# A change to a kernel

A Trainium2 kernel in raw Bass. Each change is traced through the code before it is run; then its result is given, and at the end why.

## The inputs

From the reference program:

~~~python
D_MODEL = 1024
BATCH = 1
SEQ = 256
DEPTH = 2
D_MIX = D_MODEL
D_MLSTM = D_MIX // 2
D_SB = D_MIX - D_MLSTM
H_MLSTM = 4
DH_MLSTM = D_MLSTM // H_MLSTM
H_SB = 8
DH_SB = D_SB // H_SB
CONV_K = 4
MLSTM_CHUNK = 64
SB_BLOCK = 128
P_IN = 4 * D_MLSTM + 2 * H_MLSTM + 3 * D_SB
D_FF_DENSE = 2752
N_EXPERTS = 8
TOP_K = 2
D_FF_EXPERT = 3584
N_DENSE_LAYERS = (DEPTH + 1) // 2
N_MOE_LAYERS = DEPTH // 2
EPS = 1e-6
M_INIT = -1e30
kernel_name = 'hybrid_mlstm_stickbreak_moe'
_drawn_inputs = setup_inputs
def setup_inputs(seed: int = 0) -> dict:
    key = jax.random.key(seed)
    ks = jax.random.split(key, 20)
    f32 = jnp.float32
    nrm = lambda k, shape, fan_in: jax.random.normal(k, shape, f32) * (fan_in ** -0.5)
    return {
        'x': jax.random.normal(ks[0], (BATCH, SEQ, D_MODEL), f32),
        'norm_mix_g': 1.0 + 0.02 * jax.random.normal(ks[1], (DEPTH, D_MODEL), f32),
        'w_in': nrm(ks[2], (DEPTH, D_MODEL, P_IN), D_MODEL),
        'b_igate': 0.1 * jax.random.normal(ks[3], (DEPTH, H_MLSTM), f32),
        'b_fgate': 3.0 + 3.0 * jax.random.uniform(ks[4], (DEPTH, H_MLSTM), f32),
        'conv_w': nrm(ks[5], (DEPTH, CONV_K, 2 * D_MLSTM), CONV_K),
        'conv_b': 0.02 * jax.random.normal(ks[6], (DEPTH, 2 * D_MLSTM), f32),
        'g_mlstm': 1.0 + 0.02 * jax.random.normal(ks[7], (DEPTH, D_MLSTM), f32),
        'g_sb': 1.0 + 0.02 * jax.random.normal(ks[8], (DEPTH, D_SB), f32),
        'w_out': nrm(ks[9], (DEPTH, D_MIX, D_MODEL), D_MIX),
        'norm_ffn_g': 1.0 + 0.02 * jax.random.normal(ks[10], (DEPTH, D_MODEL), f32),
        'ffn_w_gate': nrm(ks[11], (N_DENSE_LAYERS, D_MODEL, D_FF_DENSE), D_MODEL),
        'ffn_w_up': nrm(ks[12], (N_DENSE_LAYERS, D_MODEL, D_FF_DENSE), D_MODEL),
        'ffn_w_down': nrm(ks[13], (N_DENSE_LAYERS, D_FF_DENSE, D_MODEL), D_FF_DENSE),
        'w_router': nrm(ks[14], (N_MOE_LAYERS, D_MODEL, N_EXPERTS), D_MODEL),
        'moe_w_gate': nrm(ks[15], (N_MOE_LAYERS, N_EXPERTS, D_MODEL, D_FF_EXPERT), D_MODEL),
        'moe_w_up': nrm(ks[16], (N_MOE_LAYERS, N_EXPERTS, D_MODEL, D_FF_EXPERT), D_MODEL),
        'moe_w_down': nrm(ks[17], (N_MOE_LAYERS, N_EXPERTS, D_FF_EXPERT, D_MODEL), D_FF_EXPERT),
        'norm_final_g': 1.0 + 0.02 * jax.random.normal(ks[18], (D_MODEL,), f32),
    }
def setup_inputs(seed=0):
    import zlib
    import numpy as np
    out = dict(_drawn_inputs(seed))
    spreads = {}
    factors = {'b_igate': 38.205,
     'conv_b': 3.439,
     'g_mlstm': 2.902,
     'norm_final_g': 8.381,
     'g_sb': 3.972,
     'norm_ffn_g': 3.289}
    for name, (base, spread) in spreads.items():
        noise = np.random.default_rng([zlib.crc32(name.encode()), seed]).standard_normal(out[name].shape)
        drawn = base * np.exp(spread * noise) if base else spread * noise
        out[name] = __import__('jax').numpy.asarray(drawn.astype(out[name].dtype))
    for name, factor in factors.items():
        out[name] = (out[name] * factor).astype(out[name].dtype)
    return out
~~~

## The kernel

This version passes the check below. Parts that the changes do not touch are left out, as marked.

~~~python
from contextlib import ExitStack
import concourse.bass as bass
from concourse import mybir
F32 = mybir.dt.float32
F32R = mybir.dt.float32r
BF16 = mybir.dt.bfloat16
I32 = mybir.dt.int32
ALU = mybir.AluOpType
ACT = mybir.ActivationFunctionType
AX = mybir.AxisListType
P = 128
TT = 2
D = 1024
KC = D // P
DEPTH = 2
HM, DHM = 4, 128
HS, DHS = 8, 64
CONV_K = 4
DM = HM * DHM
GATES = 4 * DM
SBC = GATES + 2 * HM
FG = HM * KC
# ... lines 23 to 25 left out
FB = 512
NEG = -1e30
EPS = 1e-6
NRAW = 6
NSPLIT = 3
PIECE = 2048
QS, KS, VS, QM, KM, VM, OM = range(7)
BLOCKS = 7
FIRST_COLUMN = [SBC, SBC + 512, SBC + 1024, 0, DM, 2 * DM, 3 * DM]
OUT_PIECES = (2, 3, 0, 1)
MIX_PIECES = 2 * BLOCKS + 4
DENSE_FULL = F_DENSE // FB
TAIL = F_DENSE - DENSE_FULL * FB
FFN_PIECES = 6 * DENSE_FULL + 3
EB = F_EXPERT // FB
JOB_PIECES = 6 * EB
MIX_BASE = [0, MIX_PIECES + FFN_PIECES]
FFN_BASE = MIX_PIECES
MOE_BASE = 2 * MIX_PIECES + FFN_PIECES
# ... lines 45 to 51 stand in the diff
def down_piece(f, half, blocks):
    return 8 + 6 * f + half if f < blocks - 1 else 6 * blocks - 2 + half
class Loop:
    def __init__(self):
        self.reg, self.per = None, {}
    def at(self, kind, value):
        return value if self.reg is None else self.reg * self.per[kind] + value
# ... lines 59 to 65 stand in the diff
    with ExitStack() as ctx:
        def sb(name, shape, dt=F32):
            return ctx.enter_context(nc.sbuf_tensor(name, shape, dt))
        def sem(name):
            return ctx.enter_context(nc.semaphore(name))
        raw = sb("raw", [P, NRAW, PIECE])
        whi = sb("whi", [P, NSPLIT, PIECE], F32R)
        wlo = sb("wlo", [P, NSPLIT, PIECE], F32R)
# ... lines 74 to 76 left out
        xT_hi = sb("xT_hi", [P, KC, TT * P], F32R)
        xT_lo = sb("xT_lo", [P, KC, TT * P], F32R)
# ... lines 79 to 86 left out
        more = sb("more", [P, 1664])
# ... lines 88 to 94 left out
        ident = sb("ident", [P, P])
# ... lines 96 to 110 left out
        convp = sb("convp", [P, KC, DEPTH * (CONV_K + 1)])
        wif = sb("wif", [P, DEPTH, 64])
        wif_hi = sb("wif_hi", [P, DEPTH, 64], F32R)
# ... lines 114 to 116 left out
        gT = sb("gT", [P, 2 * DEPTH, KC])
# ... lines 118 to 136 left out
        ps = ctx.enter_context(nc.psum_tensor("ps", [P, 8, 512], F32))
        qkp = scratch[:, 0:2080].rearrange("p (c t) -> p c t", c=8)
# ... lines 139 to 145 stand in the diff
        decay = pT = shift
        squares = more[:, P:P + 1024].rearrange("p (a t) -> p a t", a=2)
        unused = [v.rearrange("p (t d) -> p t d", t=TT) for v in
                  (scratch[:, 1536:1792], scratch[:, 1792:2048], more[:, 1152:1408], more[:, 1408:])]
        silu = scratch[:, 0:1024]
        prod = scratch[:, 1024:2048]
        slots = more[:, 0:TT * P].rearrange("p (a t) -> p a t", a=2)
# ... lines 153 to 155 left out
        diag = more[:, 1152:1152 + TT * P].rearrange("p (t n) -> p t n", t=TT)
        xT_f = qkc
        def later_keys(part, a):
            step = 768 * part + 384 * a + 256 + P
# ... lines 160 to 173 left out
        arrived = [sem(f"arrived{i}") for i in range(NRAW)]
        hi_ready = sem("hi_ready")
        lo_ready = sem("lo_ready")
        piece_used = sem("piece_used")
        x_in = [sem("x_in0"), sem("x_in1")]
# ... lines 179 to 187 stand in the diff
        hT_ready = sem("hT_ready")
        diag_ready = sem("diag_ready")
# ... lines 190 to 197 left out
        eps_ready = sem("eps_ready")
        consts = sem("consts")
# ... lines 200 to 207 stand in the diff
        h_ready = sem("h_ready")
        ssq_ready = sem("ssq_ready")
# ... lines 210 to 297 left out
        MIX_SEAM, FFN_SEAM, ROUTE_SEAM = (0, 2), 1, 3
        PER_JOB = {"piece": JOB_PIECES, "block": EB, "job": 1, "tile": TT, "half": 2, "stored": 16,
                   "part": 2 * TT}
        @block.sync
        def _(sp):
            loop = Loop()
            def load(i, parts):
                if loop.reg is not None or i >= NRAW:
                    sp.wait_ge(lo_ready, loop.at("piece", i - NRAW + 1))
                for place, src in parts:
                    sp.dma_start(place, src).then_inc(arrived[i % NRAW], 16)
            def cols(i, w, half, c0, n=FB):
                v = raw[:, i % NRAW, :].rearrange("p (k n) -> p k n", k=4)
                rows_ = w[half * 512:(half + 1) * 512, bass.ds(c0, n)]
                load(i, [(v, rows_.rearrange("(k p) n -> p k n", p=P))])
            def two_rows(i, w, r0):
                v = raw[:, i % NRAW, :].rearrange("p (k n) -> p k n", k=2)
                load(i, [(v, w[bass.ds(r0, 256), :].rearrange("(k p) n -> p k n", p=P))])
            def mixer(l):
# ... lines 317 to 334 stand in the diff
            for half in range(2):
                cols(n + half, wg, half, 0)
            for half in range(2):
                cols(n + 2 + half, wu, half, 0)
            with sp.Fori(0, DENSE_FULL - 1) as r:
                loop.reg, loop.per = r, {"piece": 6}
                for half in range(2):
                    cols(n + 4 + half, wg, half, (r + 1) * FB)
                for half in range(2):
                    cols(n + 6 + half, wu, half, (r + 1) * FB)
                for half in range(2):
                    two_rows(n + 8 + half, wd, r * FB + 256 * half)
            loop.reg = None
            n += 6 * DENSE_FULL - 2
            c0 = DENSE_FULL * FB
            for w in (wg, wu):
                v = raw[:, n % NRAW, 0:KC * TAIL].rearrange("p (k n) -> p k n", k=KC)
# ... lines 352 to 359 left out
            def job(e, next_rows=False):
# ... lines 361 to 363 left out
                for f in range(EB):
# ... lines 365 to 371 left out
                    if f == 3 and next_rows:
                        sp.wait_ge(x_sent, 16 * 2 * TT)
                        sp.wait_ge(xg_ps, loop.at("half", 2))
# ... lines 375 to 384 left out
            sp.wait_ge(table_ready, 1)
# ... lines 386 to 392 left out
            for t in range(TT):
                for c in range(2):
                    if c == 0:
                        sp.wait_ge(y_first, t + 1)
                    else:
                        sp.wait_ge(y_ready, Y_FINAL + t + 1)
                    cs = slice(512 * c, 512 * c + 512)
                    sp.dma_start(out[0, t * P:(t + 1) * P, cs], y[:, t, cs]).then_inc(stored, 16)
            sp.wait_ge(stored, 16 * 2 * TT)
        @block.gpsimd
        def _(pool):
# ... lines 404 to 411 left out
            pool.affine_select(out=ident[:], in_=ident[:], compare_op=ALU.not_equal, fill=1.0, base=0,
                               pattern=[[-1, P]], channel_multiplier=1).then_inc(ident_ready, 1)
# ... lines 414 to 441 left out
            pool.wait_ge(spare_ready, 1)
# ... lines 443 to 452 stand in the diff
            pool.dma_start(wr[:], w_router[0].rearrange("(k p) e -> p k e", p=P)).then_inc(small_in, 16)
# ... lines 454 to 545 left out
            of, names, back, part = (extra[:, i] for i in range(4))
            for r in range(EXTRA):
# ... lines 548 to 552 left out
                for t in range(TT):
                    table_op(pool.tensor_tensor(part, job_pos[:, t, 0:E], of, ALU.mult))
                    table_op(pool.tensor_tensor(part, part, back, ALU.add))
                    sum_of(job_pos[:, t, E + r:E + r + 1], part)
                    table_op(pool.tensor_tensor(part, job_w[:, t, 0:E], of, ALU.mult))
                    sum_of(job_w[:, t, E + r:E + r + 1], part)
# ... lines 559 to 562 left out
            for t in range(TT):
                for c in range(2):
                    pool.indirect_dma_start(
                        picked[t][c], None, o_by_slot,
# ... lines 567 to 573 stand in the diff
            done = [0]
            steps = [0]
# ... lines 576 to 579 left out
            def split(i):
                act.wait_ge(arrived[i % NRAW], arrival(i, loop))
                if loop.reg is not None or i >= NSPLIT:
                    act.wait_ge(piece_used, loop.at("piece", i - NSPLIT + 1))
                act.activation(whi[:, i % NSPLIT, :], raw[:, i % NRAW, :], ACT.Copy
                               ).then_inc(hi_ready, 1)
            def split_upto(i):
                while done[0] <= i:
                    split(done[0])
                    done[0] += 1
            def tables(name):
                act.preload_act_table_set(name)
            def square(u, m):
                c, t = m // TT, m % TT
                n = 3 * TT * u
                if u == 0:
                    act.wait_ge(x_in[t], 16)
                elif u < 4:
                    act.wait_ge(h_ready, 4 * (u - 1) + m + 1)
                elif m < 2 * TT - 1:
                    act.wait_ge(part_done[m], jobs)
                else:
                    act.wait_ge(job_done, jobs + 1)
                cs = slice(512 * c, 512 * c + 512)
                act.activation(y[:, t, cs], h[:, t, cs], ACT.Square, scale=D ** -0.5,
                               accum_out=ssq[:, 2 * t + c:2 * t + c + 1]).then_inc(ssq_ready, 1)
                if c == 0:
                    act.wait_ge(ssq_ready, n + 2 * t + 1)
                    act.activation(ssq_eps[:, t:t + 1], ssq[:, 2 * t:2 * t + 1], ACT.Identity,
                                   bias=eps[:]).then_inc(ssq_ready, 1)
            def root(u, t):
                act.wait_ge(ssq_ready, 3 * TT * u + 2 * TT + t + 1)
# ... lines 612 to 618 stand in the diff
                        act.wait_ge(piece_used, MIX_BASE[0] + MIX_PIECES)
                    act.activation(to[:, k, :], turned(s, half, c), ACT.Copy,
                                   scale=gT[:, s, k:k + 1]).then_inc(hT_hi_ready, 1)
            def rb_copy(s):
                act.wait_ge(rb_ps, s + 1)
                act.activation(rb[:], ps[:, 5, 0:256], ACT.Copy).then_inc(rb_ready, 1)
            def xT_copy_half(q, half, bank):
                for t in range(TT):
                    act.wait_ge(xT_ps, 2 * q + t + 1)
                    act.activation(xT_hi[:, 4 * half:4 * half + 4, t * P:(t + 1) * P],
                                   ps[:, bank + t, :].rearrange("p (c t) -> p c t", t=P), ACT.Copy
                                   ).then_inc(xT_hi_ready, 1)
            def seam(s):
                square(s, 0)
                square(s, 1)
                hT_copy(s, 0, xT_hi)
                square(s, 2)
                root(s, 0)
                square(s, 3)
                root(s, 1)
                hT_copy(s, 1, xT_hi)
# ... lines 640 to 664 stand in the diff
                split_upto(n + 2)
                def evacuate(b):
                    act.wait_ge(piece_used, n + 2 * b + 2)
                    bank = ps[:, 2 * (b % 2):2 * (b % 2) + 2, :]
                    if b == VM:
                        act.wait_ge(vm_ones, 1)
                    if b == VS and l == 0:
                        act.wait_ge(zero_rows, 16 * (E - 1))
                    act.wait_ge(rstd_ready, s + 1)
                    for t in range(TT):
                        if b == VM:
                            ins = act.activation(vm[:, t, :, 0:DHM],
                                                 bank[:, t, :].rearrange("p (h d) -> p h d", h=HM),
                                                 ACT.Copy, scale=rstd[:, t:t + 1])
                        else:
                            ins = act.activation((om if b == OM else vs)[:, t, :], bank[:, t, :],
                                                 ACT.Copy, scale=rstd[:, t:t + 1])
                        if t == 0:
                            ins.then_inc(act_step, 1)
                            steps[0] += 1
                    ins.then_inc(rows_out, 1)
# ... lines 686 to 690 left out
                def gate_columns():
                    act.wait_ge(gcol_ps, l + 1)
                    v = ps[:, 6, 64:80].rearrange("p (m t h) -> p m t h", m=2, t=TT)
                    act.activation(acol[:], v[:, 0], ACT.Copy).then_inc(gcol, 1)
                    act.activation(emcol[:], v[:, 1], ACT.Exp, scale=-1.0).then_inc(gcol, 1)
# ... lines 696 to 713 left out
                def soft(p):
# ... lines 715 to 718 left out
                    act.activation(zt[:], zt[:], ACT.Exp, scale=-1.0).then_inc(act_step, 1)
# ... lines 720 to 722 left out
                    if p < 3:
                        act.wait_ge(softp_ready, 4 * l + p + 1)
                        act.activation(soft_hi, softp[:], ACT.Copy).then_inc(soft_hi_ready, 1)
# ... lines 726 to 729 left out
                def pair_rows(p):
                    act.wait_ge(av_ps, 4 * l + p + 1)
                    c = 512 + p * P
                    act.activation(y[:, :, c:c + P], ps[:, 7, 0:256].rearrange(
                        "p (t d) -> p t d", t=TT), ACT.Copy).then_inc(av_out, 1)
# ... lines 735 to 750 stand in the diff
                        if i == 5:
                            gate_columns()
# ... lines 753 to 775 left out
                split_upto(n + 2 * BLOCKS + 2)
# ... lines 777 to 783 left out
                act.activation(msc[:, 3, :], msc[:, 2, :], ACT.Sqrt, scale=1.0 / DHM, bias=eps[:]
                               ).then_inc(mrms, 1)
                split_upto(n + 2 * BLOCKS + 3)
                xT_copy_half(q + 1, 0, 0)
                split_upto(n + 2 * BLOCKS + 4)
# ... lines 789 to 794 stand in the diff
            seam(FFN_SEAM)
            split_upto(FFN_BASE + 2)
# ... lines 797 to 800 left out
            def hid_high_dense(f, width=1024):
                act.wait_ge(prod_ready, loop.at("block", f + 1))
                act.activation(hid_hi[:, f % 2, 0:width], prod[:, 0:width], ACT.Copy
                               ).then_inc(hid_hi_ready, 1)
            n = FFN_BASE
            for i in range(4):
                if i == 1:
                    rb_copy(FFN_SEAM)
                split_upto(n + i + 3)
# ... lines 810 to 846 left out
            def gathered(o):
                for half in range(2):
                    act.wait_ge(xg_ps, loop.at("half", 2 * o + half + 1))
                    act.activation(xT_hi[:, 4 * half:4 * half + 4, 0:P],
                                   ps[:, 2 + half, :].rearrange("p (c t) -> p c t", t=P),
                                   ACT.Copy).then_inc(xg_hi_ready, 1)
            def scatter_matrix():
                act.wait_ge(scatT_ps, loop.at("job", 2 - E))
                act.activation(scatT[:], ps[:, 6, 0:256].rearrange("p (t c) -> p t c", t=TT),
                               ACT.Copy).then_inc(scatT_ready, 1)
# ... lines 857 to 901 left out
            def start_of_job(first=False):
                if first:
                    for k in range(KC):
                        if k % 2 == 0:
                            act.wait_ge((xg_first, xg_ps)[k // 2 % 2], k // 4 + 1)
                        act.activation(xT_hi[:, k, 0:P], first_rows(k), ACT.Copy,
                                       scale=gT[:, ROUTE_SEAM, k:k + 1]).then_inc(xg_first_hi, 1)
# ... lines 909 to 939 left out
        def _(dve):
            loop = Loop()
            done = [0]
# ... lines 943 to 947 left out
            def both(step):
# ... lines 949 to 952 left out
            def split(i):
                dve.wait_ge(hi_ready, loop.at("piece", i + 1))
                dve.tensor_tensor(wlo[:, i % NSPLIT, :], raw[:, i % NRAW, :],
                                  whi[:, i % NSPLIT, :].bitcast(F32), ALU.subtract).then_inc(lo_ready, 1)
            def split_upto(i):
                while done[0] <= i:
                    split(done[0])
                    done[0] += 1
# ... lines 961 to 976 left out
            def token_diagonal(s):
                reciprocals(s)
                for t in range(TT):
                    dve.tensor_scalar(diag[:, t, :], ident[:], rstd[:, t:t + 1], None, ALU.mult
                                      ).then_inc(diag_ready, 1)
            def hT_rest(s, half):
                for c in range(4):
                    k = 4 * half + c
                    if c % 2 == 0:
                        dve.wait_ge(hT_hi_ready, 8 * s + k + 2)
                    dve.scalar_tensor_tensor(xT_lo[:, k, :], turned(s, half, c), gT[:, s, k:k + 1],
                                             xT_hi[:, k, :].bitcast(F32), ALU.mult, ALU.subtract
                                             ).then_inc(hT_ready, 1)
            def seam(s, used, first_piece):
                add_rows(used, s)
                split_upto(first_piece + 1)
                hT_rest(s, 1)
                token_diagonal(s)
                split_upto(first_piece + 2)
            def xT_rest_half(q, half, bank):
                for t in range(TT):
                    dve.wait_ge(xT_hi_ready, 2 * q + t + 1)
                    v = slice(4 * half, 4 * half + 4), slice(t * P, (t + 1) * P)
                    dve.tensor_tensor(xT_lo[:, v[0], v[1]],
                                      ps[:, bank + t, :].rearrange("p (c t) -> p c t", t=P),
                                      xT_hi[:, v[0], v[1]].bitcast(F32), ALU.subtract
                                      ).then_inc(xT_ready, 1)
            def mixer(l):
                n, q, s = MIX_BASE[l], 2 * l, MIX_SEAM[l]
                if l:
                    dve.wait_ge(hid_ready, DENSE_FULL + 1)
# ... lines 1008 to 1033 stand in the diff
                    dve.wait_ge(piece_used, n + 2 * b + 2)
                    dve.wait_ge(rb_ready, s + 1)
                    bank = ps[:, 2 * (b % 2):2 * (b % 2) + 2, :].rearrange(
                        "p b (c t) -> p (b c) t", t=256)
                    if b == QS:
                        ins = dve.scalar_tensor_tensor(qsT[:], bank, DHS ** -0.5, token_scale(4),
                                                       ALU.mult, ALU.mult)
                    else:
                        g = b - QM
                        to = ksT[:] if b == KS else qkp[:, 4 * g:4 * g + 4, 3:259]
                        ins = dve.tensor_tensor(to, bank, token_scale(4), ALU.mult)
                    ins.then_inc(cols_out, 1)
                def convolve(g, part):
                    dve.wait_ge(cols_out, 4 * l + g + 3)
                    for tap in range(CONV_K):
# ... lines 1049 to 1066 left out
                def gate_inputs():
                    dve.wait_ge(grow_ps, l + 1)
                    dve.wait_ge(small_in, SMALL)
# ... lines 1070 to 1125 left out
                        dve.tensor_tensor(y[:, t, 512:], y[:, t, 512:], g[:, 512:], ALU.mult
                                          ).then_inc(y_ready, 1)
# ... lines 1128 to 1134 stand in the diff
                        if i == 2:
                            gate_inputs()
# ... lines 1137 to 1143 stand in the diff
                        if i % 2 == 0 and 4 <= i <= 10:
                            soft(i // 2 - 2)
                        if i in (8, 10):
                            split_upto(n + i + 3)
# ... lines 1148 to 1155 left out
                split_upto(n + 2 * BLOCKS + 2)
# ... lines 1157 to 1183 left out
            def add_rows(used, s):
                for m in range(4):
# ... lines 1186 to 1192 left out
                    part = h[:, t, 512 * c:512 * c + 512]
                    dve.tensor_tensor(part, part, ps[:, 4 + 2 * t + c, :], ALU.add).then_inc(h_ready, 1)
# ... lines 1195 to 1305 left out
            def add_job():
                dve.wait_ge(job_done, loop.at("job", 1))
                dve.wait_ge(picked_added, 4)
                for c in range(2):
                    for t in range(TT):
                        m = TT * c + t
                        dve.wait_ge(scat_ps, loop.at("part", m + 5 - 4 * E))
# ... lines 1313 to 1413 left out
        def _(pe):
            loop = Loop()
            def passes(acc, x_hi, x_lo, w_hi, w_lo, start, stop, weights_move):
                for m, (a, b) in enumerate(((x_hi, w_hi), (x_lo, w_hi), (x_hi, w_lo))):
                    lhs, rhs = (a, b) if weights_move else (b, a)
                    ins = pe.matmul(acc, lhs, rhs, start=start and m == 0, stop=stop and m == 2,
                                    skip_group_check=True)
                return ins
            def piece(i, k):
                pe.wait_ge(lo_ready, loop.at("piece", i + 1))
                return (whi[:, i % NSPLIT, :].rearrange("p (k n) -> p k n", k=k),
                        wlo[:, i % NSPLIT, :].rearrange("p (k n) -> p k n", k=k))
            def keep_busy(n, bank):
                for _ in range(n):
                    pe.matmul(ps[:, bank, 0:P], zero_b[:], zero_b[:], start=True, stop=True,
                              skip_group_check=True)
            def transpose_y(tiles, half, t, bank):
                pe.wait_ge(y_ready, tiles + t + 1)
                for c in range(4):
                    c0 = 512 * half + c * P
                    ins = pe.transpose(ps[:, bank + t, c * P:(c + 1) * P], y[:, t, c0:c0 + P],
# ... lines 1435 to 1444 stand in the diff
                    c0 = 512 * half + c * P
                    ins = pe.transpose(turned(s, half, c)[:, t * P:(t + 1) * P], h[:, t, c0:c0 + P],
# ... lines 1447 to 1469 stand in the diff
            def token_scales(s):
# ... lines 1471 to 1502 left out
            def columns_out(i, half, bank, between=None):
                hi, lo = piece(i, 4)
                for c in range(4):
                    acc = ps[:, bank + c // 2, 256 * (c % 2):256 * (c % 2) + 256]
                    for k in range(4):
                        kk = 4 * half + k
# ... lines 1509 to 1515 left out
            def tokens_out(i, half, bank, between=None):
                hi, lo = piece(i, 4)
                for t in range(TT):
                    s = slice(t * P, (t + 1) * P)
                    for k in range(4):
                        kk = 4 * half + k
# ... lines 1522 to 1527 left out
            def two_rows_out(i, hi_of, lo_of, first, last, chunks=(0, 1), tiles=(0, 1), seam=None):
                hi, lo = piece(i, 2)
                order = [(t, c) for t in tiles for c in range(2)]
                if last:
                    order = [(t, c) for c in range(2) for t in tiles]
                for m, (t, c) in enumerate(order):
                    s = slice(c * 512, (c + 1) * 512)
                    for kk in chunks:
                        ins = passes(ps[:, 4 + 2 * t + c, :], hi_of(kk, t), lo_of(kk, t),
                                     hi[:, kk, s], lo[:, kk, s], start=first and kk == 0,
                                     stop=last and kk == 1, weights_move=True)
# ... lines 1539 to 1541 left out
                        transpose_h(seam, 0, m - 1)
                if 1 in chunks and 1 in tiles:
# ... lines 1544 to 1553 stand in the diff
                    pe.wait_ge(wif_ready, 1)
                    for k in range(KC):
                        w = slice(HM * k, HM * k + FG + HM)
                        ins = passes(ps[0:FG + HM, 7, 0:256], xT_hi[:, k, :], xT_lo[:, k, :],
# ... lines 1558 to 1569 stand in the diff
                        for t in range(TT):
                            c = 64 + 8 * m + 4 * t
                            ins = pe.transpose(ps[:, 6, c:c + HM], rows[r][:, t * P:(t + 1) * P],
                                               ident[0:HM, 0:HM])
# ... lines 1574 to 1586 left out
                def head_values(hd):
# ... lines 1588 to 1592 left out
                    acc = ps[:, HEAD_BANK[hd], :]
# ... lines 1594 to 1630 left out
                for b in range(BLOCKS):
# ... lines 1632 to 1635 left out
                    elif b == KM:
# ... lines 1637 to 1639 left out
                    for half in range(2):
                        i = 2 * b + half
                        out_of = tokens_out if b in (VS, VM, OM) else columns_out
                        if b == 0:
                            first_columns_out(n + i, half, s)
# ... lines 1645 to 1655 stand in the diff
                            pair_values(i // 2 - 3)
                        if i % 2 == 0 and 4 <= i <= 10:
# ... lines 1658 to 1663 left out
                def out_rows(i, chunks=(0, 1), tiles=(0, 1)):
                    c0 = 2 * OUT_PIECES[i]
                    two_rows_out(n + 2 * BLOCKS + i,
                                 lambda kk, t: xT_hi[:, c0 + kk, t * P:(t + 1) * P],
                                 lambda kk, t: xT_lo[:, c0 + kk, t * P:(t + 1) * P],
# ... lines 1669 to 1690 left out
            pe.wait_ge(ident_ready, 1)
# ... lines 1692 to 1708 left out
            def down(i, f):
                pe.wait_ge(hid_ready, loop.at("block", f + 1))
                for half in range(2):
                    def part(v):
# ... lines 1713 to 1728 left out
            for m in range(2):
                pe.wait_ge((scaled, up_scaled)[m], DENSE_FULL)
                pe.wait_ge(lo_ready, n + 1)
                hi = whi[:, n % NSPLIT, 0:KC * TAIL].rearrange("p (k n) -> p k n", k=KC)
                lo = wlo[:, n % NSPLIT, 0:KC * TAIL].rearrange("p (k n) -> p k n", k=KC)
# ... lines 1734 to 1744 left out
            hi, lo = piece(n, 2)
            hv = [v[:, DENSE_FULL % 2, 0:512].rearrange("p (k t) -> p k t", k=2)
                  for v in (hid_hi, hid_lo)]
            for m in range(4):
# ... lines 1749 to 1751 left out
                for kk, k0 in ((0, 0), (1, 64)):
                    ins = passes(ps[:, 4 + 2 * t + c, :], hv[0][k0:, kk, ts], hv[1][k0:, kk, ts],
                                 hi[k0:, kk, cs], lo[k0:, kk, cs], start=False, stop=kk == 1,
                                 weights_move=True)
# ... lines 1756 to 1762 left out
            for half in range(2):
# ... lines 1764 to 1766 left out
                for k in range(4 * half, 4 * half + 4):
                    pe.wait_ge(hT_hi_ready, 8 * s + k + 1)
# ... lines 1769 to 1786 left out
            def gather(o, first=False):
# ... lines 1788 to 1791 left out
                for c in range(KC):
# ... lines 1793 to 1795 left out
                    to = first_rows(c) if first else ps[:, 2 + c // 4, P * (c % 4):P * (c % 4) + P]
# ... lines 1797 to 1807 left out
            def product(i, bank, gathering=None):
                for half in range(2):
                    if gathering is not None:
                        pe.wait_ge(xg_ready, loop.at("half", 2 * gathering + half + 1))
                    hi, lo = piece(n + i + half, 4)
                    for k in range(4):
                        kk = 4 * half + k
# ... lines 1815 to 1826 left out
            def down_piece_job(f, half):
                hi, lo = piece(n + down_piece(f, half, EB), 2)
                last = f == EB - 1 and half == 1
                order = [(kk, c) for kk in range(2) for c in range(2)]
                if last:
                    order = [(kk, c) for c in range(2) for kk in range(2)]
# ... lines 1833 to 1901 left out
def arrival(i, loop):
    last = FFN_BASE + FFN_PIECES - 1
    more = 16 if i >= last and (i - last) % NRAW == 0 else 0
    n = 16 * (i // NRAW + 1) + more
    return n if loop.reg is None else loop.reg * (16 * (loop.per["piece"] // NRAW)) + n
_INS = ['x', 'w_in', 'b_igate', 'b_fgate', 'conv_w', 'conv_b', 'g_mlstm', 'g_sb',
        'w_out', 'norm_ffn_g', 'ffn_w_gate', 'ffn_w_up', 'ffn_w_down', 'w_router', 'moe_w_gate',
        'moe_w_up', 'moe_w_down', 'norm_final_g']
def kernel(**inputs):
    import numpy as np
# ... lines 1912 to 1914 left out
    arrays, args = {}, []
    for name in _INS:
        a = np.ascontiguousarray(inputs[name])
        arrays[f"in_{name}_dram"] = a
        args.append(nc.dram_tensor(f"in_{name}_dram", a.shape, mybir.dt.from_np(a.dtype),
                                   kind="ExternalInput").ap())
    w = inputs["w_in"][:, :, GATES:SBC].reshape(DEPTH, KC, P, 2, HM).transpose(2, 0, 3, 1, 4)
    arrays["w_gates_dram"] = np.ascontiguousarray(w.reshape(P, DEPTH * 2 * FG))
    args.append(nc.dram_tensor("w_gates_dram", (P, DEPTH * 2 * FG), F32, kind="ExternalInput").ap())
# ... lines 1924 to 1929 stand in the diff
    return r.results[0]["out_dram"]
~~~

## The check

Each version is built for the chip and then run in the instruction-level simulator with its race detector on. The run must end, and the outputs must be finite and agree with the reference within bounds. A version can fail by a data race, a semaphore race, a deadlock, NaN or inf, wrong values, a read of memory that it has not written, or a refusal by the build. The simulator fills memory that was never written with NaN and refuses most reads of bytes that still belong to an earlier tile.

## Change 1, to the kernel above

~~~diff
--- before.py
+++ after.py
@@ -45,7 +45,7 @@
 EXTRA = 3
 HEAD_BANK = (4, 5, 0, 1)
 GATHER_BANK = (2, 3, 4, 6)
-BEFORE_X, BEFORE_PIECE, BEFORE_CHOICE, BEFORE_SLOTS = 30, 44, 36, 8
+BEFORE_X, BEFORE_CHOICE, BEFORE_SLOTS = 58, 36, 8
 JOBS = E + EXTRA
 def gate_piece(f, half):
     return half if f == 0 else 4 + 6 * (f - 1) + half
@@ -59,7 +59,7 @@
 DUMP = E * P
 def trunk(nc, x, w_in, b_igate, b_fgate, conv_w, conv_b, g_mlstm, g_sb, w_out,
           norm_ffn_g, ffn_w_gate, ffn_w_up, ffn_w_down, w_router, moe_w_gate, moe_w_up,
-          moe_w_down, norm_final_g, w_gates, g_columns, out):
+          moe_w_down, norm_final_g, w_gates, g_columns, x_columns, conv_columns, out):
     max_rows = nc.dram_tensor("max_rows", (DEPTH, HM, TT * P), F32, kind="Internal").ap()
     x_by_slot = nc.dram_tensor("x_by_slot", (DUMP + 2 * TT * P, D), F32, kind="Internal").ap()
     o_by_slot = nc.dram_tensor("o_by_slot", ((E - 1) * P, D), F32, kind="Internal").ap()
@@ -139,7 +139,6 @@
         no_keys = sticks[:, 0:P]
         soft_hi = sticks[:, P:P + 768].rearrange("p (b t) -> p b t", b=2)
         soft_lo = sticks[:, P + 768:].rearrange("p (b t) -> p b t", b=2)
-        convrow = more[0:10, P:P + 1024]
         zt = more[:, P:P + 768].rearrange("p (b t) -> p b t", b=2)
         softp = more[:, P + 768:].rearrange("p (b t) -> p b t", b=2)
         aT = zt
@@ -179,9 +178,13 @@
         small_in = sem("small_in")
         zero_ready = sem("zero_ready")
         ident_ready = sem("ident_ready")
-        first_half_in = sem("first_half_in")
+        xc_in = [sem("xc_in0"), sem("xc_in1"), sem("xc_in2")]
+        half_in = [sem("half_in0"), sem("half_in1")]
         first_hi = sem("first_hi")
         first_lo = sem("first_lo")
+        second_hi = sem("second_hi")
+        second_lo = sem("second_lo")
+        convp_in = sem("convp_in")
         gT_in = sem("gT_in")
         hT_ps = sem("hT_ps")
         hT_hi_ready = sem("hT_hi_ready")
@@ -200,8 +203,6 @@
         vm_ones = sem("vm_ones")
         wif_in = sem("wif_in")
         pool_step = sem("pool_step")
-        conv_ps = sem("conv_ps")
-        convp_ready = sem("convp_ready")
         wif_hi_ready = sem("wif_hi_ready")
         wif_ready = sem("wif_ready")
         sums_out = sem("sums_out")
@@ -317,18 +318,31 @@
                 n = MIX_BASE[l]
                 for b in range(BLOCKS):
                     for half in range(2):
-                        if (l, b, half) != (0, 0, 0):
+                        if (l, b) != (0, 0):
                             cols(n + 2 * b + half, w_in[l], half, FIRST_COLUMN[b])
+                        if (l, b, half) == (0, 1, 0):
+                            for t in range(TT):
+                                sp.dma_start(h[:, t, :], x[0, t * P:(t + 1) * P, :]
+                                             ).then_inc(x_in[t], 16)
                 for i in range(4):
                     two_rows(n + 2 * BLOCKS + i, w_out[l], 256 * OUT_PIECES[i])
-            for t in range(TT):
-                sp.dma_start(h[:, t, :], x[0, t * P:(t + 1) * P, :]).then_inc(x_in[t], 16)
-            sp.dma_start(raw[:, 0, 0:PIECE // 2].rearrange("p (k n) -> p k n", k=2),
-                         w_in[0][0:2 * P, FIRST_COLUMN[0]:FIRST_COLUMN[0] + FB]
-                         .rearrange("(k p) n -> p k n", p=P)).then_inc(first_half_in, 16)
-            sp.dma_start(raw[:, 0, PIECE // 2:].rearrange("p (k n) -> p k n", k=2),
-                         w_in[0][2 * P:4 * P, FIRST_COLUMN[0]:FIRST_COLUMN[0] + FB]
-                         .rearrange("(k p) n -> p k n", p=P)).then_inc(arrived[0], 16)
+            def first_columns(g, k0, k1):
+                sp.dma_start(xT_f[:, k0:k1, :],
+                             x_columns[:, TT * P * k0:TT * P * k1].rearrange("p (k t) -> p k t", t=TT * P)
+                             ).then_inc(xc_in[g], 16)
+            def first_rows_of(i, part, to):
+                sp.dma_start(raw[:, i, PIECE // 2 * part:PIECE // 2 * (part + 1)]
+                             .rearrange("p (k n) -> p k n", k=2),
+                             w_in[0][(4 * i + 2 * part) * P:(4 * i + 2 * part + 2) * P,
+                                     FIRST_COLUMN[0]:FIRST_COLUMN[0] + FB]
+                             .rearrange("(k p) n -> p k n", p=P)).then_inc(to, 16)
+            first_columns(0, 0, 2)
+            first_rows_of(0, 0, half_in[0])
+            first_columns(1, 2, 4)
+            first_rows_of(0, 1, arrived[0])
+            first_columns(2, 4, 8)
+            first_rows_of(1, 0, half_in[1])
+            first_rows_of(1, 1, arrived[1])
             mixer(0)
             n = FFN_BASE
             wg, wu, wd = ffn_w_gate[0], ffn_w_up[0], ffn_w_down[0]
@@ -443,10 +457,6 @@
             pool.tensor_copy(spare_row[:].rearrange("p t c -> p (t c)"), iota_i[:, 0:2 * TT]
                              ).then_inc(spare_ready, 1)
             for l in range(DEPTH):
-                r0 = l * (CONV_K + 1)
-                pool.dma_start(convrow[r0:r0 + CONV_K, :], conv_w[l]).then_inc(small_in, 16)
-                pool.dma_start(convrow[r0 + CONV_K:r0 + CONV_K + 1, :],
-                               conv_b[l:l + 1, :]).then_inc(small_in, 16)
                 for i, b in enumerate((b_igate, b_fgate)):
                     pool.dma_start(gbias[:, l, i:i + 1],
                                    b[l].rearrange("(h o) -> h o", o=1)).then_inc(small_in, 16)
@@ -567,7 +577,7 @@
                         bass.IndirectOffsetOnAxis(ap=slot_out[:, t, c:c + 1], axis=0)
                         ).then_inc(picked_in, 16)
         CONSTS = 11
-        SMALL = 16 * 9
+        SMALL = 16 * 5
         @block.scalar
         def _(act):
             loop = Loop()
@@ -612,7 +622,7 @@
                 act.activation(rms[:, t:t + 1], ssq[:, 2 * t + 1:2 * t + 2], ACT.Sqrt,
                                bias=ssq_eps[:, t:t + 1]).then_inc(rms_ready, 1)
             def hT_copy(s, half, to):
-                act.wait_ge(hT_ps, 4 * s + 2 * half + TT)
+                act.wait_ge(hT_ps, 4 * (s - 1) + 2 * half + TT)
                 for c in range(4):
                     k = 4 * half + c
                     if s == FFN_SEAM and k == 2 * OUT_PIECES[3]:
@@ -640,25 +650,38 @@
             def mixer(l):
                 n, q, s = MIX_BASE[l], 2 * l, MIX_SEAM[l]
                 if l == 0:
+                    def xT_high(k0, k1):
+                        for k in range(k0, k1):
+                            act.activation(xT_hi[:, k, :], xT_f[:, k, :], ACT.Copy,
+                                           scale=gT[:, s, k:k + 1]).then_inc(hT_hi_ready, 1)
+                    def high_part(i, c0, c1, ready):
+                        act.activation(whi[:, i, c0:c1], raw[:, i, c0:c1], ACT.Copy).then_inc(ready, 1)
                     act.wait_ge(gT_in, 16)
-                    hT_copy(s, 0, xT_hi)
-                    act.wait_ge(first_half_in, 16)
-                    act.activation(whi[:, 0, 0:PIECE // 2], raw[:, 0, 0:PIECE // 2], ACT.Copy
-                                   ).then_inc(first_hi, 1)
+                    act.wait_ge(xc_in[0], 16)
+                    xT_high(0, 2)
+                    act.wait_ge(half_in[0], 16)
+                    high_part(0, 0, 512, first_hi)
+                    high_part(0, 512, 1024, first_hi)
+                    act.wait_ge(xc_in[1], 16)
+                    xT_high(2, 4)
                     act.wait_ge(arrived[0], 16)
-                    act.activation(whi[:, 0, PIECE // 2:], raw[:, 0, PIECE // 2:], ACT.Copy
-                                   ).then_inc(hi_ready, 1)
-                    done[0] = 1
+                    high_part(0, 1024, PIECE, hi_ready)
+                    act.wait_ge(xc_in[2], 16)
+                    xT_high(4, 8)
+                    act.wait_ge(half_in[1], 16)
+                    high_part(1, 0, 1024, second_hi)
+                    act.wait_ge(arrived[1], 16)
+                    high_part(1, 1024, PIECE, hi_ready)
+                    done[0] = 2
+                    split_upto(n + 2)
+                    act.wait_ge(wif_in, 16)
+                    act.activation(wif_hi[:], wif[:], ACT.Copy).then_inc(wif_hi_ready, 1)
                     square(s, 0)
-                    square(s, 1)
-                    split_upto(n + 1)
-                    hT_copy(s, 1, xT_hi)
                     square(s, 2)
                     root(s, 0)
+                    square(s, 1)
                     square(s, 3)
                     root(s, 1)
-                    act.wait_ge(wif_in, 16)
-                    act.activation(wif_hi[:], wif[:], ACT.Copy).then_inc(wif_hi_ready, 1)
                     act.wait_ge(consts, CONSTS)
                 else:
                     seam(s)
@@ -735,16 +758,12 @@
                 for b in range(BLOCKS):
                     for half in range(2):
                         i = 2 * b + half
-                        if i == 1:
+                        if i == 2 - l:
                             rb_copy(s)
                         if i < 13:
                             split_upto(n + i + 3)
                         if half == 1 and b in (VS, VM, OM):
                             evacuate(b)
-                        if i == 2 and l == 0:
-                            act.wait_ge(conv_ps, 1)
-                            act.activation(convp[:], ps[:, 6, 128:208].rearrange(
-                                "p (c k) -> p c k", c=KC), ACT.Copy).then_inc(convp_ready, 1)
                         if i == 2:
                             gate_rows()
                             tables("exp_and_others")
@@ -789,6 +808,7 @@
                 split_upto(n + 2 * BLOCKS + 5)
             act.dma_start(gT[:].rearrange("p s k -> p (s k)"), g_columns).then_inc(gT_in, 16)
             act.dma_start(wif[:].rearrange("p l c -> p (l c)"), w_gates).then_inc(wif_in, 16)
+            act.dma_start(convp[:].rearrange("p c k -> p (c k)"), conv_columns).then_inc(convp_in, 16)
             tables("sqrt_and_others")
             act.wait_ge(eps_ready, 1)
             mixer(0)
@@ -1008,26 +1028,38 @@
                 dve.memset(qkp[:, :, 0:3], 0.0).then_inc(dve_step, 1)
                 steps[0] += 1
                 if l == 0:
+                    def xT_low(k0, k1):
+                        for k in range(k0, k1):
+                            dve.wait_ge(hT_hi_ready, k + 1)
+                            dve.scalar_tensor_tensor(xT_lo[:, k, :], xT_f[:, k, :], gT[:, s, k:k + 1],
+                                                     xT_hi[:, k, :].bitcast(F32), ALU.mult,
+                                                     ALU.subtract).then_inc(hT_ready, 1)
+                    def low_part(i, c0, c1, ready):
+                        dve.tensor_tensor(wlo[:, i, c0:c1], raw[:, i, c0:c1],
+                                          whi[:, i, c0:c1].bitcast(F32), ALU.subtract
+                                          ).then_inc(ready, 1)
                     dve.wait_ge(gT_in, 16)
-                    hT_rest(s, 0)
+                    xT_low(0, 2)
                     dve.wait_ge(first_hi, 1)
-                    dve.tensor_tensor(wlo[:, 0, 0:PIECE // 2], raw[:, 0, 0:PIECE // 2],
-                                      whi[:, 0, 0:PIECE // 2].bitcast(F32), ALU.subtract
-                                      ).then_inc(first_lo, 1)
+                    low_part(0, 0, 512, first_lo)
+                    dve.wait_ge(first_hi, 2)
+                    low_part(0, 512, 1024, first_lo)
+                    xT_low(2, 4)
                     dve.wait_ge(hi_ready, 1)
-                    dve.tensor_tensor(wlo[:, 0, PIECE // 2:], raw[:, 0, PIECE // 2:],
-                                      whi[:, 0, PIECE // 2:].bitcast(F32), ALU.subtract
-                                      ).then_inc(lo_ready, 1)
-                    done[0] = 1
-                    split_upto(n + 1)
-                    hT_rest(s, 1)
-                    dve.wait_ge(ident_ready, 1)
-                    token_diagonal(s)
+                    low_part(0, 1024, PIECE, lo_ready)
+                    xT_low(4, 8)
+                    dve.wait_ge(second_hi, 1)
+                    low_part(1, 0, 1024, second_lo)
+                    dve.wait_ge(hi_ready, 2)
+                    low_part(1, 1024, PIECE, lo_ready)
+                    done[0] = 2
+                    split_upto(n + 2)
                     dve.wait_ge(wif_hi_ready, 1)
                     dve.tensor_tensor(wif_lo[:], wif[:], wif_hi[:].bitcast(F32), ALU.subtract
                                       ).then_inc(wif_ready, 1)
+                    dve.wait_ge(ident_ready, 1)
+                    token_diagonal(s)
                     dve.wait_ge(consts, CONSTS)
-                    split_upto(n + 2)
                 else:
                     seam(s, n, n)
                 def evacuate(b):
@@ -1128,7 +1160,9 @@
                 for b in range(BLOCKS):
                     for half in range(2):
                         i = 2 * b + half
-                        if half == 1 and b in (QS, KS, QM, KM):
+                        if l == 0 and i == 2:
+                            evacuate(QS)
+                        if half == 1 and b in (QS, KS, QM, KM) and (l, b) != (0, QS):
                             evacuate(b)
                         if i < 13 and i not in (8, 10):
                             split_upto(n + i + 3)
@@ -1137,7 +1171,7 @@
                         if i == 3:
                             gate_rows()
                         if i == 8:
-                            dve.wait_ge(convp_ready, 1)
+                            dve.wait_ge(convp_in, 16)
                             convolve(0, 0)
                         if i == 10:
                             convolve(1, 0)
@@ -1435,10 +1469,7 @@
                                        ident[:])
                 ins.then_inc(xT_ps, 1)
             def transpose_h(s, half, t):
-                if s == 0:
-                    pe.wait_ge(x_in[t], 16)
-                else:
-                    pe.wait_ge(h_ready, 4 * (s - 1) + 2 * half + t + 1)
+                pe.wait_ge(h_ready, 4 * (s - 1) + 2 * half + t + 1)
                 if half == 1 and s < ROUTE_SEAM:
                     pe.wait_ge(hT_ready, 8 * s + 4)
                 for c in range(4):
@@ -1447,23 +1478,30 @@
                                        ident[:])
                 ins.then_inc(hT_ps, 1)
             def first_columns_out(i, half, s):
-                if i:
+                if i > 1:
                     pe.wait_ge(lo_ready, i + 1)
                 hi, lo = (v[:, i % NSPLIT, :].rearrange("p (k n) -> p k n", k=4) for v in (whi, wlo))
                 for two in range(2):
-                    if i == 0:
-                        pe.wait_ge((first_lo, lo_ready)[two], 1)
-                    for c in range(4):
+                    both = (2 * two, 2 * two + 1)
+                    order = [(c, k) for c in range(4) for k in both]
+                    if i == 0 and two == 0:
+                        order = [(c, k) for k in both for c in range(4)]
+                    if i == 1:
+                        pe.wait_ge((second_lo, lo_ready)[two], (1, 2)[two])
+                    if (i, two) == (0, 1):
+                        pe.wait_ge(lo_ready, 1)
+                    for c, k in order:
                         acc = ps[:, c // 2, 256 * (c % 2):256 * (c % 2) + 256]
-                        for k in (2 * two, 2 * two + 1):
-                            kk = 4 * half + k
-                            if c == 0:
-                                pe.wait_ge(hT_ready, 8 * s + kk + 1)
-                            ins = passes(acc, xT_hi[:, kk, :], xT_lo[:, kk, :],
-                                         hi[:, k, c * P:(c + 1) * P], lo[:, k, c * P:(c + 1) * P],
-                                         start=half == 0 and k == 0 and c % 2 == 0,
-                                         stop=half == 1 and k == 3, weights_move=False)
-                    if half == 0 and two == 0:
+                        kk = 4 * half + k
+                        if c == 0:
+                            pe.wait_ge(hT_ready, 8 * s + kk + 1)
+                            if i == 0 and two == 0:
+                                pe.wait_ge(first_lo, k + 1)
+                        ins = passes(acc, xT_hi[:, kk, :], xT_lo[:, kk, :],
+                                     hi[:, k, c * P:(c + 1) * P], lo[:, k, c * P:(c + 1) * P],
+                                     start=half == 0 and k == 0 and c % 2 == 0,
+                                     stop=half == 1 and k == 3, weights_move=False)
+                    if half == 0 and two == 0 and s:
                         for t in range(TT):
                             transpose_h(s, 1, t)
                 ins.then_inc(piece_used, 1)
@@ -1544,10 +1582,6 @@
                     ins.then_inc(piece_used, 1)
             def mixer(l):
                 n, q, s = MIX_BASE[l], 2 * l, MIX_SEAM[l]
-                if l == 0:
-                    for t in range(TT):
-                        transpose_h(s, 0, t)
-                    keep_busy(BEFORE_PIECE, 6)
                 def gates():
                     if l == 0:
                         pe.wait_ge(consts, CONSTS)
@@ -1558,12 +1592,6 @@
                                      wif_hi[:, l, w], wif_lo[:, l, w],
                                      start=k == 0, stop=k == KC - 1, weights_move=False)
                     ins.then_inc(grow_ps, 1)
-                def conv_parameters():
-                    pe.wait_ge(small_in, SMALL)
-                    for c in range(KC):
-                        ins = pe.transpose(ps[:, 6, 128 + 10 * c:138 + 10 * c],
-                                           convrow[:, c * P:(c + 1) * P], ident[0:10, 0:10])
-                    ins.then_inc(conv_ps, 1)
                 def gate_columns():
                     pe.wait_ge(grows, l + 1)
                     for m, r in ((0, 6), (1, 5)):
@@ -1645,11 +1673,9 @@
                         else:
                             out_of(n + i, half, 2 * (b % 2),
                                    (l, i // 2 - 3) if i in (6, 8, 10) else None)
-                        if i == 1:
+                        if i == 2 - l:
                             token_scales(s)
                             gates()
-                        if i == 1 and l == 0:
-                            conv_parameters()
                         if i == 5:
                             gate_columns()
                         if i % 2 == 0 and 6 <= i <= 12:
@@ -1924,6 +1950,14 @@
     g = np.stack([inputs["norm_mix_g"], inputs["norm_ffn_g"]], axis=1).reshape(2 * DEPTH, KC, P)
     arrays["g_columns_dram"] = np.ascontiguousarray(g.transpose(2, 0, 1).reshape(P, 2 * DEPTH * KC))
     args.append(nc.dram_tensor("g_columns_dram", (P, 2 * DEPTH * KC), F32, kind="ExternalInput").ap())
+    arrays["x_columns_dram"] = np.ascontiguousarray(
+        inputs["x"][0].reshape(TT * P, KC, P).transpose(2, 1, 0).reshape(P, KC * TT * P))
+    args.append(nc.dram_tensor("x_columns_dram", (P, KC * TT * P), F32, kind="ExternalInput").ap())
+    c = np.concatenate([inputs["conv_w"], inputs["conv_b"][:, None, :]], axis=1)
+    c = c.reshape(DEPTH * (CONV_K + 1), KC, P).transpose(2, 1, 0)
+    arrays["conv_columns_dram"] = np.ascontiguousarray(c.reshape(P, KC * DEPTH * (CONV_K + 1)))
+    args.append(nc.dram_tensor("conv_columns_dram", (P, KC * DEPTH * (CONV_K + 1)), F32,
+                               kind="ExternalInput").ap())
     args.append(nc.dram_tensor("out_dram", (1, TT * P, D), F32, kind="ExternalOutput").ap())
     trunk(nc, *args)
     r = run_bass_kernel_spmd(nc, [arrays], core_ids=[0])
~~~

### Trace

1. The hunks, in order.
- Constants: `BEFORE_PIECE` goes and `BEFORE_X` becomes 58.
- `trunk` gains `x_columns` and `conv_columns`.
- `convrow`, a view of `more`, goes.
- Semaphores: `xc_in[3]`, `half_in[2]`, `second_hi`, `second_lo`, `convp_in` are added; `first_half_in`, `conv_ps`, `convp_ready` go.
- sync: x arrives transposed in `xT_f`, pieces 0 and 1 in halves, `h` after piece 2.
- gpsimd: four convrow DMAs go and `SMALL` becomes 16*5.
- scalar: `hT_copy` counts from s-1; the layer 0 prologue is rewritten, with a new order of `square` and `root`; `rb_copy` moves to `i == 2 - l`; `convp` comes by DMA.
- vector: `xT_low` and `low_part` in the prologue; `evacuate(QS)` moves to i == 2; the wait becomes `convp_in`.
- tensor: transposes of seam 0 go; `first_columns_out` is reordered; scales and gates move.
- host: two new input arrays.

2. Do the new loads fill `raw` as the splits expect? `first_rows_of(0, 0)` takes w rows 0 to 255 into columns 0:1024, `(0, 1)` rows 256 to 511 into 1024:2048, and `(1, ...)` rows 512 to 1023. Each of `half_in[0]`, `arrived[0]`, `half_in[1]`, `arrived[1]` receives one 16. `arrival(6)` is 32, which fits one earlier load of slot 0; piece 7 fits slot 1 the same way. The ACT waits cover each half. `cols` now starts at block 1, so piece 2 follows with no wait, as i < NRAW. Nothing is loaded twice.

3. Is `xT_f` written before its readers? The three DMAs cover k 0:2, 2:4 and 4:8, each on its own semaphore. ACT waits `xc_in[g]` before each `xT_high`. DVE waits `hT_hi_ready, k + 1`, which only an ACT increment made after `xc_in` can satisfy. The host layout `transpose(2, 1, 0)` gives [p, k, token], which is what the view reads. Later writes of `qkc` by the convolution follow DVE's wait for all eight. That closes both directions for ACT's reads.

4. Counts of the splits. ACT gives `first_hi` 1 and 2, `hi_ready` 1, `second_hi` 1, `hi_ready` 2, then `split_upto(2)` makes 3. DVE gives `first_lo` 1 and 2, `lo_ready` 1, `second_lo` 1, `lo_ready` 2, then 3. PE at i=0, two=0, waits `first_lo` k+1, where k=0 is columns 0:512 and k=1 is 512:1024. At i=1 it waits `second_lo` 1, then `lo_ready` 2. `hT_ready` reaches 8 through `xT_low`, matching `8 * s` for the next seam.

5. Does the k-outer order disturb PSUM accumulation? In i=0, two=0, the order is (c0,k0), (c1,k0), (c2,k0), (c3,k0), then k1. `start` is set at c=0 and c=2, the first matmul of banks 0 and 1. The Trainium skill's PSUM page says a first_mm clears the bits of the whole bank, and that later columns without it then overwrite. c=1 and c=3 come after their bank's clear and before any repeated clear, so the sums stand.

6. `hT_ps` with seam 0 gone: the first transposes are now at s=1, where `4 * (s - 1) + 2 * half + TT` is 2 and then 4. PE gives one increment per `transpose_h`, so 2 per half. The counts agree.

7. `SMALL`: two layers times two gate biases plus `wr` is 5 DMAs, or 80. The old 9 was this plus four convrow loads. `conv_columns` yields [p, k, (l, tap)], the shape of `convp`, and `convp_in` is waited before `convolve(0, 0)`.

8. The reordered statistics in the ACT prologue. The old order was squares 0, 1, 2, root 0, square 3, root 1. The new one is `square(s, 0)`, `square(s, 2)`, `root(s, 0)`, `square(s, 1)`, `square(s, 3)`, `root(s, 1)`. Does every wait on `ssq_ready` still have its increments? The mapping is `c, t = m // TT, m % TT`, and u = 0, so n = 0.
- `square(0, 0)`: c=0, t=0. Square raises `ssq_ready` to 1; the wait `n + 2 * t + 1` is 1 and passes; the Identity raises it to 2.
- `square(0, 2)`: c=1, t=0. Only the Square increments, to 3. With c=1 there is no Identity.
- `root(0, 0)`: `act.wait_ge(ssq_ready, 3 * TT * u + 2 * TT + t + 1)` is 0 + 4 + 0 + 1 = 5.
The value there is 3.

9. Could the missing two come from elsewhere? The remaining increments of seam 0 are those of `square(s, 1)` (Square and Identity) and `square(s, 3)`, which stand after `root(s, 0)` in the same ACT stream. The step per seam is `3 * TT` = 6, exactly four Squares and two Identities, so the thresholds of passing seams leave no room for another incrementer. Under `seam`, squares 0 and 1 give 4 and square 2 gives 5, which is why 5 suits that order. The diff alters the call order but neither `square` nor the quoted wait in `root`.

10. Is the wait reached? Before it ACT needs `eps_ready`, `gT_in`, the `xc_in`, `half_in` and `arrived` loads, `wif_in`, and `x_in[0]`. The `h` loads follow piece 2, which waits for nothing. `split_upto(2)` needs no `piece_used`. So ACT arrives at the wait and stays there at 3 against 5.

11. Consequences: `rms_ready` is never raised, so DVE's `token_diagonal(0)` cannot obtain its reciprocals. ACT never does `split(3)`, hence `lo_ready` stops at 3, and PE stops after piece 2 at the latest. SP can run ahead only until slots run out. No engine can release ACT.

12. Other places. `i == 2 - l` puts token scales and gates after piece 2 in layer 0, with `rb_copy` and `evacuate(QS)` at i == 2; both lie beyond the stop. Block KS writes banks 2 and 3, so the delayed evacuation of banks 0 and 1 is not overwritten by pieces 2 and 3. No earlier race shows in the printed prologue: disjoint halves are split under their own semaphores.

13. Weighing: the loads, split counts and accumulation order close. The `root(s, 0)` wait for 5 with only 3 increments ahead of it is met on every schedule, early in layer 0, before any output. The forecast is a run that hangs on the scalar queue.

Verdict before the run: it deadlocks (chance of passing: 3 in 100).

### Result

The version deadlocked.

~~~text
DeadlockException: Deadlock detected!
simulate(): machine quiescent with 23 timeline(s) still parked — deadlock:
  core 0 I-1299: parked on SemWait { wait: SyncWait { sync_type: semaphore, id: 147, ant_name: Some("ssq_ready"), wait_mode: sem_ge_imm, wait_value: Some(5), wait_reg: None }, receive_overhead_ns: 8 }
  core 0 I-2775: parked on SemWait { wait: SyncWait { sync_type: semaphore, id: 148, ant_name: Some("rms_ready"), wait_mode: sem_ge_imm, wait_value: Some(2), wait_reg: None }, receive_overhead_ns: 7 }
  core 0 I-4381: parked on SemWait { wait: SyncWait { sync_type: semaphore, id: 128, ant_name: Some("diag_ready"), wait_mode: sem_ge_imm, wait_value: Some(2), wait_reg: None }, receive_overhead_ns: 29 }
[cut]
~~~

## Trying a fix

Step 8 found it: the `ssq_ready` wait for 5 is `root(s, 0)`, with only 3 increments ahead. The `rms_ready` and `diag_ready` waits follow from it. `square(s, 1)` must supply its two increments before that root. The message is cut after three timelines.

~~~diff
--- before.py
+++ after.py
@@ -678,7 +678,7 @@
                     act.activation(wif_hi[:], wif[:], ACT.Copy).then_inc(wif_hi_ready, 1)
                     square(s, 0)
+                    square(s, 1)
                     square(s, 2)
                     root(s, 0)
-                    square(s, 1)
                     square(s, 3)
                     root(s, 1)
~~~

The increments now run 2, 4, 5, so `root(s, 0)` passes at 5, and `square(s, 3)` brings the 6 that `root(s, 1)` wants. The new wait for `x_in[1]` before the root is safe, since that load depends on no engine. The risk lies in code that the hang hid: the moved `token_scales`, `gates` and `evacuate(QS)`, whose waits partly rest on left-out lines. The printed ones close, so a pass is likely. Chance of passing: 85 in 100.

The patched version passed the check.

The run confirms that ACT gets past `root(s, 0)` and that the check passes; the patched version was not run on a chip. The patch cures the fault: the root again finds its increments ahead of it. It gives up part of the new order, as tile 0's `root(s, 0)` waits for `x_in[1]` once more. The moved `token_scales`, `gates` and `evacuate(QS)` passed with the rest, and no run tested them alone.

## Why change 1 failed

The deciding rule comes from the code: a wait needs increments that do not stand behind it on its own queue. The kernel before the change kept it by issuing squares 0, 1 and 2 before the root of tile 0, giving 2 + 2 + 1 = 5. The Trainium skill's PSUM page calls the ScalarE queue strict FIFO, so a chip would hang too (not run).

The trace in hindsight. Steps 8 and 9 decided it, and they hold. Step 3's remark on later writes of `qkc` by the convolution and step 11's reading of `token_diagonal` rested on left-out lines. The trace passed over a second fault of the same order: `square(s, 1)` waits for `n + 2 * t + 1` = 3 before its Identity, a value that squares 0 and 2 already supply, so that wait would no longer prove its own Square done. It lies behind the hang, and no run showed it; in the patched version that square starts at 2, so its own Square supplies the 3.

To carry over. When calls that share a counting semaphore are reordered on one engine, recompute the count ahead of each absolute wait in the new order. Check both that it can be reached and that no other call's increment reaches it early.
